# A change to a kernel

A Trainium2 kernel in Tile. Each change is traced through the code before it is run; then its result is given, and at the end why.

## The inputs

From the reference program:

~~~python
D_MODEL = 1024
BATCH = 1
SEQ = 256
DEPTH = 2
GRID_W = 64
CTX_LEN = 256
HEAD_DIM = 64
HGRN_HEADS = 4
HGRN_DK = 64
HGRN_DV = 64
HGRN_CHUNK = 64
HGRN_QK = HGRN_HEADS * HGRN_DK
HGRN_W = HGRN_HEADS * HGRN_DV
LB_MIN = 1e-6
NA_HEADS = 4
NA_WIN_ROWS = 8
NA_WIN_COLS = 16
NA_KEY_COLS = 2 * NA_WIN_COLS
NA_W = NA_HEADS * HEAD_DIM
SWA_Q_HEADS = 8
SWA_KV_HEADS = 2
SWA_GROUP = SWA_Q_HEADS // SWA_KV_HEADS
SWA_WINDOW = 128
SWA_BLOCK = 128
SWA_W = SWA_Q_HEADS * HEAD_DIM
SWA_KV_W = SWA_KV_HEADS * HEAD_DIM
ROPE_BASE = 10000.0
MIX_W = HGRN_W + NA_W + SWA_W
IN_W = 3 * HGRN_QK + 2 * HGRN_W + 3 * NA_W + SWA_W + 2 * SWA_KV_W
N_EXPERTS = 16
N_GROUPS = 4
TOP_K = 2
D_EXPERT = 512
LN_EPS = 1e-5
RMS_EPS = 1e-6
NEG = -1e30
kernel_name = 'hybrid_hgrn2_natten_swa_moe_dit'
F32 = jnp.float32
_drawn_inputs = setup_inputs
def setup_inputs(seed: int = 0) -> dict:
    key = jax.random.key(seed)
    ks = jax.random.split(key, 21)
    nrm = jax.random.normal
    beta = (8.0 * DEPTH) ** -0.25
    d = D_MODEL
    return {
        'x': nrm(ks[0], (BATCH, SEQ, d), F32),
        'c': nrm(ks[1], (BATCH, d), F32),
        'ctx': nrm(ks[2], (BATCH, CTX_LEN, d), F32),
        'c_ctx': nrm(ks[3], (d,), F32),
        'w_ada': nrm(ks[4], (DEPTH, d, 6 * d), F32) * (0.5 * d ** -0.5),
        'b_ada': nrm(ks[5], (DEPTH, 6 * d), F32) * 0.02,
        'w_in': nrm(ks[6], (DEPTH, d, IN_W), F32) * d ** -0.5,
        'lb_logits': nrm(ks[7], (DEPTH, 2, HGRN_QK), F32),
        'hgrn_norm': 1.0 + 0.1 * nrm(ks[8], (DEPTH, HGRN_DV), F32),
        'na_rpb': 0.02 * nrm(ks[9], (DEPTH, NA_HEADS, 2 * NA_WIN_ROWS - 1, 2 * NA_WIN_COLS - 1), F32),
        'swa_sink': nrm(ks[10], (DEPTH, SWA_Q_HEADS), F32),
        'w_out': nrm(ks[11], (DEPTH, MIX_W, d), F32) * (MIX_W ** -0.5 * beta),
        'ln1_g': 1.0 + 0.1 * nrm(ks[12], (DEPTH, d), F32),
        'ln1_b': 0.02 * nrm(ks[13], (DEPTH, d), F32),
        'ln2_g': 1.0 + 0.1 * nrm(ks[14], (DEPTH, d), F32),
        'ln2_b': 0.02 * nrm(ks[15], (DEPTH, d), F32),
        'w_router': nrm(ks[16], (d, N_EXPERTS), F32) * d ** -0.5,
        'router_bias': 0.01 * nrm(ks[17], (N_EXPERTS,), F32),
        'w_gate': nrm(ks[18], (DEPTH, N_EXPERTS, d, D_EXPERT), F32) * d ** -0.5,
        'w_up': nrm(ks[19], (DEPTH, N_EXPERTS, d, D_EXPERT), F32) * d ** -0.5,
        'w_down': nrm(ks[20], (DEPTH, N_EXPERTS, D_EXPERT, d), F32) * (D_EXPERT ** -0.5 * beta),
    }
def setup_inputs(seed=0):
    import zlib
    import numpy as np
    out = dict(_drawn_inputs(seed))
    spreads = {}
    factors = {'ctx': 4.136,
     'b_ada': 3.148,
     'lb_logits': 3.161,
     'hgrn_norm': 5.998,
     'na_rpb': 200.0,
     'swa_sink': 8.0,
     'router_bias': 2.704}
    for name, (base, spread) in spreads.items():
        noise = np.random.default_rng([zlib.crc32(name.encode()), seed]).standard_normal(out[name].shape)
        drawn = base * np.exp(spread * noise) if base else spread * noise
        out[name] = __import__('jax').numpy.asarray(drawn.astype(out[name].dtype))
    for name, factor in factors.items():
        out[name] = (out[name] * factor).astype(out[name].dtype)
    return out
~~~

## The kernel

This version passes the check below. Parts that the changes do not touch are left out, as marked.

~~~python
from contextlib import ExitStack
import numpy as np
import concourse.bass as bass
import concourse.tile as tile
from concourse import mybir
F32 = mybir.dt.float32
F32R = mybir.dt.float32r
BF16 = mybir.dt.bfloat16
I32 = mybir.dt.int32
U32 = mybir.dt.uint32
U8 = mybir.dt.uint8
AF = mybir.ActivationFunctionType
OP = mybir.AluOpType
AX = mybir.AxisListType
P = 128
D = 1024
KB = 8
NX = 256
NT = 512
DEPTH = 2
NE = 16
POOL_EVERY = 8
FE = 512
ALPHA = (2.0 * DEPTH) ** 0.25
LN_EPS = 1e-5
RMS_EPS = 1e-6
LB_MIN = 1e-6
NEG = -1e30
HUGE = 3.0e38
BIG = 1024.0
CAPS = (128, 96)
C_ID, C_BLK, C_ROT = 0, 128, 256
C_COS, C_SIN = 384, 640
C_SWA = 896
C_IOTA = 1920
C_PIDX = 2048
C_LT = 2049
C_W = 2065
T_TRI, T_MSK, T_W = 0, 128, 128 + 7 * 128
K = 256
PIECE = 8 * K
G_X, G_B, G_C, G_D, G_E = 0, 16 * K, 32 * K, 48 * K, 96 * K
N_E = 4
G_W = G_E + N_E * PIECE
def _constants():
    c = np.zeros((P, C_W), np.float32)
    i = np.arange(P)
    c[:, C_ID:C_ID + P] = np.eye(P)
    c[:, C_BLK:C_BLK + P] = (i[:, None] // 64 == i[None, :] // 64) / 64.0
    rot = np.zeros((P, P), np.float32)
    for m in range(P):
        if m % 32 < 16:
            rot[m + 16, m] = -1.0
        else:
            rot[m - 16, m] = 1.0
    c[:, C_ROT:C_ROT + P] = rot
    inv = (np.float32(10000.0) ** (-np.arange(16, dtype=np.float32) / np.float32(16))).astype(np.float32)
    t = np.arange(NX)
    pos = np.where((i % 64 < 32)[:, None], (t // 64)[None, :], (t % 64)[None, :]).astype(np.float32)
    ang = pos * inv[i % 16][:, None]
    c[:, C_COS:C_COS + NX] = np.cos(ang)
    c[:, C_SIN:C_SIN + NX] = np.sin(ang)
    for qb in range(2):
        q = qb * P + i
        k = np.arange(NX)
        c[:, C_SWA + qb * 512:C_SWA + qb * 512 + NX] = np.where(
            np.abs(q[:, None] - k[None, :]) <= 128, 0.0, NEG)
    c[:, C_IOTA:C_IOTA + P] = i[None, :] + 1
    c[:, C_PIDX] = i
    c[:, C_LT:C_LT + 16] = (np.arange(4)[None, :] < np.arange(4)[:, None]).reshape(1, 16)
    w = np.zeros((P, T_W), np.float32)
    w[:, T_TRI:T_TRI + P] = i[:, None] < i[None, :]
    m = w[:, T_MSK:].reshape(P, 7, P)
    s, t = i[:, None], i[None, :]
    for n, b in enumerate((8, 16, 32, 64)):
        m[:, n] = (s // (2 * b) == t // (2 * b)) & (s // b != t // b)
    m[:, 4] = (s // 8 == t // 8) & (s <= t)
    m[:, 5] = (s // 8 == t // 8) & (s > t)
    m[:, 6] = s == t
    w[:, T_MSK:] = m.reshape(P, 7 * P)
    return c, w
COLS = ["nk0", "nq0", "nv0", "nk1", "nq1", "nv1", "af0", "ab0", "aq0", "ai0", "ag0", "sk", "sv", "sq0", "sq1",
        "sq2", "sq3", "af1", "ab1", "aq1", "ai1", "ag1"]
def _columns():
    base = {"aq": 0, "af": 256, "ab": 512, "ai": 768, "ag": 1024, "nq": 1280, "nk": 1536, "nv": 1792}
    a = lambda lo, n: list(range(lo, lo + n))
    out = []
    for c in COLS:
        if c == "sk":
            out += a(2560, 128)
        elif c == "sv":
            out += a(2688, 128)
        elif c[:2] == "sq":
            j = int(c[2])
            out += a(2048 + 64 * j, 64) + a(2048 + 64 * (j + 4), 64)
        else:
            out += a(base[c[:2]] + 128 * int(c[2]), 128)
    return out
def _layout(inp):
    g = {k: np.asarray(v) for k, v in inp.items()}
    o = {}
    o["xc"] = np.concatenate([g["x"][0], g["ctx"][0]], axis=0)
    o["cc"] = np.stack([g["c"][0], g["c_ctx"]], axis=-1).reshape(P, KB * 2)
    w = g["w_ada"].reshape(DEPTH, P, KB, 6, P, 2, 4)
    o["w_ada"] = w.transpose(0, 3, 5, 1, 2, 6, 4).reshape(DEPTH, 12, P, KB * 512)
    o["b_ada"] = g["b_ada"].reshape(DEPTH, 6, P, KB).transpose(2, 0, 1, 3).reshape(P, DEPTH * 6 * KB)
    w = g["w_in"][:, :, _columns()].reshape(DEPTH, P, KB, 11, 2, P)
    o["w_in"] = w.transpose(0, 3, 1, 4, 2, 5).reshape(DEPTH, 11, P, PIECE)
    rows = list(range(512))
    for j in range(4):
        rows += list(range(512 + 64 * j, 576 + 64 * j)) + list(range(512 + 64 * (j + 4), 576 + 64 * (j + 4)))
    w = g["w_out"][:, rows, :].reshape(DEPTH, 4, 2, P, D)
    o["w_out"] = w.transpose(0, 1, 3, 2, 4).reshape(DEPTH, 4, P, PIECE)
    lnv = np.stack([g["ln1_g"], g["ln1_b"], g["ln2_g"], g["ln2_b"]], axis=1)
    o["lnr"] = lnv.reshape(DEPTH * 4, D)
    o["lnv"] = lnv.reshape(DEPTH, 4, P, KB).transpose(2, 0, 1, 3).reshape(P, DEPTH * 4 * KB)
    o["lbl"] = g["lb_logits"].reshape(DEPTH, 2, 2, P).transpose(3, 0, 1, 2).reshape(P, DEPTH * 4)
    o["hnorm"] = np.concatenate([g["hgrn_norm"], g["hgrn_norm"]], axis=1).T
    o["sink"] = np.broadcast_to(g["swa_sink"].reshape(1, DEPTH * 8), (P, DEPTH * 8))
    o["w_router"] = g["w_router"].reshape(P, KB * NE)
    o["rbias"] = np.broadcast_to(g["router_bias"].reshape(1, NE), (P, NE))
    rpb = g["na_rpb"]
    q = np.arange(NX)
    qr, qc = q // 64, q % 64
    cs = np.clip(qc - 8, 0, 48)
    dr = np.clip(qr[None, :] - qr[:, None] + 7, 0, 14)
    dc = np.clip(qc[None, :] - qc[:, None] + 15, 0, 30)
    inside = (qc[None, :] >= cs[:, None]) & (qc[None, :] < cs[:, None] + 16)
    b = np.where(inside[None, None], rpb[:, :, dr, dc], np.float32(NEG))
    o["nabias"] = b.reshape(DEPTH, 4, 2, P, NX).transpose(0, 3, 2, 1, 4).reshape(DEPTH, P, 8 * NX)
    for n in ("w_gate", "w_up"):
        o[n] = g[n].reshape(DEPTH * NE, P, KB * FE)
    o["w_down"] = g["w_down"].reshape(DEPTH * NE, P, 4 * D)
    o["consts"], o["consts2"] = _constants()
    return {k: np.ascontiguousarray(v) for k, v in o.items()}
class _Builder:
    def __init__(self, tc, ap, out, dbg=None, caps=CAPS):
        self.tc, self.nc, self.ap, self.out, self.dbg, self.caps = tc, tc.nc, ap, out, dbg or {}, caps
    def dump(self, name, t):
        if name in self.dbg:
            self.nc.sync.dma_start(self.dbg[name], t)
    def run(self):
        tc = self.tc
        with ExitStack() as ctx:
            pool = lambda name, bufs, **k: ctx.enter_context(tc.tile_pool(name=name, bufs=bufs, **k))
            self.cp = pool("const", 1)
            self.sp = pool("scratch", 2)
            self.ps = pool("ps", 8, space=bass.MemoryType.PSUM)
            self.dp = pool("dram", 1, space=bass.MemoryType.DRAM)
            self.G = self.cp.tile([P, G_W], F32, name="G")
            self.GR = self.cp.tile([P, 48 * K], F32R, name="GR")
            full = lambda o, n: self.G[:, o:o + KB * n].rearrange("p (k t) -> p k t", k=KB)
            self.x = full(G_X, NT)
            self.ys = [full(G_X, NT), full(G_X + 8 * K, NX)]
            self.xt = [self.g(G_X + tb * D, D) for tb in range(4)]
            v = lambda o: self.GR[:, o:o + 16 * K].rearrange("p (k t) -> p k t", k=KB)
            self.Fh, self.Fl = v(0), v(16 * K)
            self.lastw = None
            self.nsp = self.ne = self.nsub = self.pool_every = 0
            self.setup()
            for l in range(DEPTH):
                self.h2d = self.dp.tile([NX if l else NT, D], F32, name=f"h2d{l}")
                self.mixer(l)
                self.moe(l)
    def g(self, off, n):
        return self.G[:, off:off + n]
    def bank(self, name):
        return self.ps.tile([P, 512], F32, tag="bank", name=name)
    def st(self, name, n, dt=F32, bufs=2):
        return self.sp.tile([P, n], dt, tag=name, name=name, bufs=bufs)
    def spiece(self, src):
        t = self.g(G_E + (self.ne % N_E) * PIECE, PIECE)
        self.ne += 1
        self.late(self.nc.sync.dma_start(t, src))
        return t
    def late(self, ld):
        if self.lastw:
            self.tc.add_manual_dep(ld.ins, self.lastw.ins.name, mybir.DependencyInfo(
                mybir.DependencyClass.NoSync, mybir.DependencyReason.DATA), reason="behind the last expert")
    def split(self, raw):
        n = raw.shape[1]
        u = n // 512
        base, m = self.srange
        if self.nsp % m + u > m:
            self.nsp += m - self.nsp % m
        o = base + (self.nsp % m) * 1024
        self.nsp += u
        hi, lo = self.GR[:, o:o + n], self.GR[:, o + n:o + 2 * n]
        self.nc.scalar.copy(hi, raw)
        self.nsub += 1
        eng = self.nc.gpsimd if self.pool_every and self.nsub % self.pool_every == 0 else self.nc.vector
        eng.tensor_sub(lo, raw, hi.bitcast(F32))
        return hi, lo
    def setup(self):
        nc, ap, cp = self.nc, self.ap, self.cp
        small = {"cc": KB * 2, "b_ada": DEPTH * 48, "lnv": DEPTH * 32, "lbl": DEPTH * 4, "hnorm": DEPTH,
                 "sink": DEPTH * 8, "w_router": KB * NE, "rbias": NE}
        self.s = {k: cp.tile([P, n], F32, name="s_" + k) for k, n in small.items()}
        con = self.con = cp.tile([P, C_W], F32, name="con")
        self.ident = con[:, C_ID:C_ID + P]
        nc.scalar.dma_start(self.s["cc"], ap["cc"])
        nc.scalar.dma_start(con[:, 0:P], ap["consts"][:, 0:P])
        nc.scalar.dma_start(self.s["b_ada"], ap["b_ada"])
        self.sT = cp.tile([P, KB, 32], F32, name="sT")
        nc.vector.memset(self.sT, 0.0)
        cc = self.s["cc"].rearrange("p (k s) -> p k s", s=2)
        nc.scalar.activation(self.sT[:, :, 0:2], cc, AF.Sigmoid)
        nc.vector.tensor_mul(self.sT[:, :, 0:2], self.sT[:, :, 0:2], cc)
        self.mod = [cp.tile([P, 6, KB, 2], F32, name=f"mod{i}") for i in range(DEPTH)]
        aw = [self.g(o, 2 * PIECE) for o in (G_D, G_D + 2 * PIECE, G_D + 4 * PIECE, G_B)]
        xin = [self.g(G_C + 4 * K * i, D) for i in range(4)]
        load = lambda n, s, h: nc.sync.dma_start(aw[n], ap["w_ada"][0, 2 * s + h])
        load(0, 1, 0)
        for tb in range(4):
            nc.sync.dma_start(xin[tb], ap["xc"][tb * P:(tb + 1) * P, :])
        load(1, 0, 0)
        self.first = [self.spiece(ap["w_in"][0, i]) for i in (0, 1)]
        load(2, 1, 1)
        self.first.append(self.spiece(ap["w_in"][0, 2]))
        load(3, 0, 1)
        nc.sync.dma_start(con[:, P:], ap["consts"][:, P:])
        for k in small:
            if k not in ("cc", "b_ada"):
                nc.sync.dma_start(self.s[k], ap[k])
        self.ada(0, 1, 0, aw[0])
        for tb in range(4):
            xv = xin[tb].rearrange("t (p k) -> t k p", k=KB)
            for h in range(2):
                pb = self.bank(f"xtp{tb}{h}")
                for k in range(4):
                    nc.tensor.transpose(pb[:, k * P:(k + 1) * P], xv[:, h * 4 + k, :], self.ident)
                src = pb.rearrange("p (k t) -> p k t", k=4)
                dst = self.x[:, h * 4:h * 4 + 4, tb * P:(tb + 1) * P]
                if h:
                    nc.scalar.copy(dst, src)
                else:
                    nc.vector.tensor_copy(dst, src)
        self.ada(0, 0, 0, aw[1])
        self.aw = aw
    def setup2(self):
        nc, ap, cp, con = self.nc, self.ap, self.cp, self.con
        c2 = self.g(G_B + 3 * D, T_W)
        nc.scalar.dma_start(c2, ap["consts2"])
        self.tri = cp.tile([P, P], BF16, name="tri")
        nc.vector.tensor_copy(self.tri, c2[:, T_TRI:T_TRI + P])
        mk = cp.tile([P, 7, P], U8, name="masks")
        nc.vector.tensor_copy(mk, c2[:, T_MSK:].rearrange("p (a b) -> p a b", a=7))
        self.mask = mk
        self.Sd = cp.tile([P, 512], F32, name="Sd")
        nc.gpsimd.memset(self.Sd, 0.0)
        self.lt = cp.tile([P, 4, 4], BF16, name="lt")
        nc.vector.tensor_copy(self.lt, con[:, C_LT:C_LT + 16].rearrange("p (i j) -> p i j", i=4))
        self.one = cp.tile([P, P], BF16, name="one")
        nc.vector.memset(self.one, 1.0)
        self.eps = cp.tile([P, 1], F32, name="eps")
        nc.vector.memset(self.eps, RMS_EPS)
        self.nsink = cp.tile([P, DEPTH * 8], F32, name="nsink")
        nc.vector.tensor_scalar_mul(self.nsink, self.s["sink"], -1.0)
        lb = self.s["lbl"]
        t = cp.tile([P, 4, 4], F32, name="lbt")
        self.lb = cp.tile([P, DEPTH, 4], F32, name="lb")
        self.lb1m = cp.tile([P, DEPTH, 4], F32, name="lb1m")
        nc.vector.tensor_max(t[:, 0], lb[:, 0:4], lb[:, 4:8])
        nc.vector.tensor_sub(t[:, 1], lb[:, 0:4], t[:, 0])
        nc.vector.tensor_sub(t[:, 2], lb[:, 4:8], t[:, 0])
        nc.scalar.activation(t[:, 1:3], t[:, 1:3], AF.Exp)
        nc.vector.tensor_add(t[:, 3], t[:, 1], t[:, 2])
        nc.vector.reciprocal(t[:, 3], t[:, 3])
        nc.vector.tensor_mul(t[:, 1], t[:, 1], t[:, 3])
        nc.vector.tensor_mul(t[:, 2], t[:, 2], t[:, 3])
        nc.vector.tensor_sub(self.lb[:, 0], t[:, 1], t[:, 1])
        nc.vector.tensor_add(t[:, 2], t[:, 2], t[:, 1])
        nc.vector.tensor_sub(self.lb[:, 1], t[:, 2], t[:, 1])
        nc.vector.tensor_scalar_max(self.lb, self.lb, LB_MIN)
        nc.vector.tensor_scalar(self.lb1m, self.lb, -1.0, 1.0, op0=OP.mult, op1=OP.add)
    def ada(self, l, s, hf, w=None):
        nc = self.nc
        if w is None:
            src = self.ap["w_ada"][l, 2 * s + hf]
            w = [self.spiece(src[:, i * PIECE:(i + 1) * PIECE]) for i in range(2)]
        else:
            w = [w[:, 0:PIECE], w[:, PIECE:2 * PIECE]]
        pb = self.bank("ada")
        for kb in range(KB):
            g = 32 * (kb % 4)
            nc.tensor.matmul(pb[g:g + 32, :], self.sT[:, kb, :], w[kb // 4][:, (kb % 4) * 512:(kb % 4 + 1) * 512],
                             start=kb < 4, stop=kb >= 4, tile_position=(0, g))
        ev = self.st("vt", 512)
        nc.scalar.copy(ev, pb)
        pt = self.bank("adaT")
        for k in range(4):
            nc.tensor.transpose(pt[:, k * P:(k + 1) * P], ev[:, k * P:(k + 1) * P], self.ident)
        red = self.st("adar", 8).rearrange("p (k s) -> p k s", s=2)
        nc.vector.tensor_reduce(red, pt.rearrange("p (k g s) -> p k s g", k=4, g=4)[:, :, 0:2, :], axis=AX.X,
                                op=OP.add)
        o = (l * 6 + s) * KB + 4 * hf
        b = self.s["b_ada"][:, o:o + 4]
        nc.vector.tensor_tensor(self.mod[l][:, s, 4 * hf:4 * hf + 4], red, b[:, :, None].to_broadcast([P, 4, 2]),
                                op=OP.add)
    def block(self, pb, w, kbs, t, first, last):
        hi, lo = w
        for n, kb in enumerate(kbs):
            c = slice(n * P, (n + 1) * P)
            for i, (a, m) in enumerate(((hi, self.Fh), (hi, self.Fl), (lo, self.Fh))):
                self.nc.tensor.matmul(pb[:, t], a[:, c], m[:, kb, t], start=first and n == 0 and i == 0,
                                      stop=last and n == len(kbs) - 1 and i == 2)
    def ncols(self, c):
        return self.nq if c[:2] in ("aq", "ag", "nq", "sq") else NT
    def start0(self):
        nc = self.nc
        cols = COLS[:6]
        sc = self.st("sc1", 16).rearrange("p (k s) -> p k s", s=2)
        pbs = {}
        post = None
        for part in range(2):
            ks = range(4 * part, 4 * part + 4)
            nc.vector.tensor_scalar_add(sc[:, ks[0]:ks[-1] + 1], self.mod[0][:, 1, ks[0]:ks[-1] + 1], 1.0)
            for kb in ks:
                h = self.st("tmp", 512)
                for c in range(2):
                    t = slice(c * NX, c * NX + NX)
                    nc.vector.tensor_scalar(h[:, t], self.x[:, kb, t], sc[:, kb, c:c + 1],
                                            self.mod[0][:, 0, kb, c:c + 1], op0=OP.mult, op1=OP.add)
                nc.scalar.copy(self.Fh[:, kb], h)
                nc.vector.tensor_sub(self.Fl[:, kb], h, self.Fh[:, kb].bitcast(F32))
            for i, c in enumerate(cols):
                if not part:
                    pbs[c] = self.bank(c)
                o = (i % 2) * 1024 + 512 * part
                self.block(pbs[c], self.split(self.first[i // 2][:, o:o + 512]), ks, slice(0, NT), part == 0, part == 1)
                if part:
                    nxt = self.evict(0, c, pbs[c])
                    if post:
                        post()
                    post = nxt
                elif i in (1, 4):
                    s = int(i == 1)
                    self.ada(0, s, 1, self.aw[3 - s])
        post()
        self.setup2()
    def start1(self):
        self.first = []
        cols = COLS[:6]
        post = None
        for g in (0, 2, 4):
            for i in range(g, g + 2):
                if i % 2 == 0:
                    self.first.append(self.spiece(self.ap["w_in"][1, i // 2]))
            ws = [self.split(self.first[i // 2][:, (i % 2) * 1024:(i % 2 + 1) * 1024]) for i in range(g, g + 2)]
            pbs = [self.bank(c) for c in cols[g:g + 2]]
            for h in range(2):
                for i in range(2):
                    c = cols[g + i]
                    if h and self.ncols(c) == NX:
                        continue
                    self.block(pbs[i], ws[i], range(KB), slice(h * NX, (h + 1) * NX), True, True)
            for i in range(2):
                nxt = self.evict(1, cols[g + i], pbs[i])
                if post:
                    post()
                post = nxt
        post()
    def proj(self, l, cols, fills=0):
        post = None
        for c in cols:
            i = COLS.index(c)
            if i % 2 == 0:
                self.wi = self.spiece(self.ap["w_in"][l, i // 2])
            pb = self.bank(c)
            w = self.split(self.wi[:, (i % 2) * 1024:(i % 2 + 1) * 1024])
            self.block(pb, w, range(KB), slice(0, self.ncols(c)), True, True)
            nxt = self.evict(l, c, pb)
            if post:
                post()
            post = nxt
            yield
            if i % 2 and fills:
                fills -= 1
                self.fill()
        if post:
            post()
    def fill(self, n=1):
        for _ in range(n):
            if self.adas:
                a = self.adas.pop(0)
                self.ada(*a)
                if a[1:] == (5, 1):
                    self.vectors(a[0])
    def mixer(self, l):
        self.srange, self.nsp = (32 * K, 4), 0
        nc, ap = self.nc, self.ap
        last = l == DEPTH - 1
        nq = self.nq = NX if last else NT
        B, C, Dg = G_B, G_C, G_D
        self.qn = [self.g(B + b * 512, 512) for b in range(2)]
        self.kn = [self.g(B + 1024 + b * 512, 512) for b in range(2)]
        self.vn = self.g(B + 2048, 1024).rearrange("p (t c) -> p t c", t=4)
        self.ks = self.g(B + 3072, 512)
        self.vs = self.g(B + 3584, 512).rearrange("p (t c) -> p t c", t=4)
        self.qs = [self.g(C + j * 512, 512) for j in range(4)]
        self.nb = self.g(C + 2048, 2048).rearrange("p (a k) -> p a k", a=8)
        self.hv = self.g(Dg + 24 * K, 1024).rearrange("p (t c) -> p t c", t=4)
        self.y = self.ys[l]
        self.wi = None
        self.direct = False
        self.npp = self.npt = 0
        self.late(nc.sync.dma_start(self.nb.rearrange("p a k -> p (a k)"), ap["nabias"][l]))
        self.adas = [(l, s, h) for s in (2, 4, 3, 5) for h in range(2)]
        if l == 0:
            self.adas += [(1, s, h) for s in (1, 0) for h in range(2)]
        def args(j):
            if j < 2:
                return (self.qn[j], self.kn[j],
                        lambda hh, k: self.vn[:, k, j * P + 64 * hh:j * P + 64 * hh + 64], 2 + j, None)
            o = l * 8 + j - 2
            return (self.qs[j - 2], self.ks, lambda hh, k: self.vs[:, k, 64 * hh:64 * hh + 64], 2 + j,
                    [self.nsink[:, o:o + 1], self.nsink[:, o + 4:o + 5]])
        def ux(*js):
            for j in js:
                yield from self.heads_x(*args(j), na=j if j < 2 else None)
        def uc(*js):
            for j in js:
                if not last:
                    yield from self.heads_c(*args(j))
        def fills(n):
            for _ in range(n):
                self.fill()
                yield
        def weave(*gs):
            live = list(gs)
            while live:
                for p in list(live):
                    for _ in range(p[1]):
                        if p in live and next(p[0], StopIteration) is StopIteration:
                            live.remove(p)
        pj = lambda a, b, n=0: self.proj(l, COLS[a:b], n)
        if l == 0:
            self.start0()
        else:
            self.start1()
        weave((pj(6, 12, 3), 1), (ux(0, 1), 2))
        weave((self.hgrn(l, 0), 2), (pj(12, 16, 2), 1), (uc(0, 1), 1))
        weave((pj(16, 22, 2), 1), (ux(2, 3), 2))
# ... lines 444 to 464 left out
    def ysplit(self, b, c):
        t = slice(c * NX, (c + 1) * NX)
        self.nc.scalar.copy(self.Fh[:, b, t], self.y[:, b, t])
        self.nc.vector.tensor_sub(self.Fl[:, b, t], self.y[:, b, t], self.Fh[:, b, t].bitcast(F32))
    def out_y(self, py, yb, c):
        t = slice(c * NX, (c + 1) * NX)
        if self.direct:
            self.nc.scalar.copy(self.Fh[:, yb, t], py[:, :NX])
            self.nc.vector.tensor_sub(self.Fl[:, yb, t], py[:, :NX], self.Fh[:, yb, t].bitcast(F32))
        else:
            self.nc.scalar.copy(self.y[:, yb, t], py[:, :NX])
    def vectors(self, l):
# ... lines 477 to 490 left out
        self.wA = self.sp.tile([P, 2, KB, NE], F32, tag="wA", name="wA", bufs=1)
# ... lines 492 to 499 left out
        self.vd = self.dp.tile([8, D], F32, name=f"vd{l}")
        nc.scalar.dma_start(self.vd[:, :].rearrange("r (p k) -> p r k", k=KB),
                            md.rearrange("p r c k -> p (r c) k"))
    def vload(self, dst, row):
        self.late(self.nc.sync.dma_start(dst, row.to_broadcast([P, D])))
        return dst
    def xres(self, c):
        for tb in range(2 * c, 2 * c + 2):
            self.nc.sync.dma_start(self.xt[tb], self.ap["xc"][tb * P:(tb + 1) * P, :])
    def vecs(self, l):
        vd, lnr = self.vd, self.ap["lnr"]
        rows = [("g1", 0, vd[0:1, :]), ("A2", 0, vd[2:3, :]), ("B2", 0, vd[4:5, :]), ("g1", 1, vd[1:2, :]),
                ("l1g", 0, lnr[4 * l:4 * l + 1, :]), ("l1b", 0, lnr[4 * l + 1:4 * l + 2, :]),
                ("A2", 1, vd[3:4, :]), ("B2", 1, vd[5:6, :])]
        self.V = {}
        for i, (n, c, r) in enumerate(rows):
            if i == 4:
                yield
            if l == 0 or c == 0:
                self.V[n, c] = self.vload(self.g((G_D if i < 4 else G_C) + i % 4 * D, D), r)
    def outproj(self, l, c):
        nc = self.nc
# ... lines 522 to 524 left out
        def mm(n, tb, w):
            kb = order[n]
            t = slice(c * NX + tb * P, c * NX + tb * P + P)
            for h in range(2):
                m = slice(h * 512, (h + 1) * 512)
                for i, (a, b) in enumerate(((self.Fh, w[0]), (self.Fl, w[0]), (self.Fh, w[1]))):
                    nc.tensor.matmul(pbs[tb][h], a[:, kb, t], b[:, m], start=n == 0 and i == 0,
                                     stop=n == KB - 1 and i == 2)
# ... lines 533 to 559 left out
    def normed(self, z, sm, junk):
        nc = self.nc
        nmu, vs = self.st("nmu", 1, bufs=4), self.st("vs", 1, bufs=4)
        nc.vector.tensor_scalar_mul(nmu, sm, -1.0 / D)
        nc.scalar.activation(junk, z, AF.Square, bias=nmu, accum_out=vs)
        rstd = self.rsqrt(vs)
        nc.vector.tensor_scalar(z, z, nmu, rstd, op0=OP.add, op1=OP.mult)
    def ln1(self, l, c):
# ... lines 568 to 571 left out
        for tb in range(2):
            g = 2 * c + tb
            z, h2 = self.g(G_B + g * D, D), self.g(G_D + (4 + tb) * D, D)
            for h in range(2):
                m = slice(h * 512, (h + 1) * 512)
# ... lines 577 to 582 left out
            if g == self.nq // P - 1:
                nc.scalar.activation(self.st("sg", 1), z[:, 0:1], AF.Sigmoid)
            hT = self.g(G_D + (6 + tb) * D, D)
            zv = z.rearrange("t (p k) -> t k p", k=KB)
            for h in range(2):
# ... lines 588 to 599 left out
            tt(h2, h2, V["B2", c], op=OP.add)
            nc.sync.dma_start(self.h2d[g * P:(g + 1) * P, :], h2)
            nc.gpsimd.tensor_mul(self.xt[g], z, V["l1g", 0])
            nc.gpsimd.tensor_add(self.xt[g], self.xt[g], V["l1b", 0])
            yield
    def evict(self, l, c, pb):
        nc = self.nc
        n = self.ncols(c)
        if c[0] == "a":
            b = int(c[2])
            arr = lambda k: self.g(G_D + k * 512, 512)
            d = {"af": 0, "ab": 1}.get(c[:2])
            if d is not None:
# ... lines 613 to 641 left out
    def vtrans(self, pb, dst):
        nc = self.nc
        t = self.st("vt", 512)
        nc.scalar.copy(t, pb)
        def post():
            pt = self.bank("vT")
            for tb in range(4):
                nc.tensor.transpose(pt[:, tb * P:(tb + 1) * P], t[:, tb * P:(tb + 1) * P], self.ident)
            nc.scalar.copy(dst, pt.rearrange("t (b c) -> t b c", b=4))
        return post
    def rope(self, v):
        nc, con = self.nc, self.con
        pr = self.bank("rot")
        nc.tensor.matmul(pr[:, :NX], con[:, C_ROT:C_ROT + P], v, start=True, stop=True)
        t = self.st("tmp", 512)[:, :NX]
        nc.vector.tensor_tensor(t, pr[:, :NX], con[:, C_SIN:C_SIN + NX], op=OP.mult)
        nc.vector.tensor_tensor(v, v, con[:, C_COS:C_COS + NX], op=OP.mult)
        nc.vector.tensor_add(v, v, t)
    def hgrn(self, l, b):
        nc, nq = self.nc, self.nq
        arr = lambda k: self.g(G_D + k * 512, 512)
        I, J, k0, k1, q, sg, X, E = (arr(i) for i in range(8))
        kk = (k0, k1)
        lv = [self.g(G_D + 16 * K + i * 512, 512) for i in range(4)]
        tt = nc.vector.tensor_tensor
        flat = lambda t, c, n: t[:, :n].rearrange("p (n h c) -> p n h c", h=2, c=c)
# ... lines 668 to 672 left out
        S = self.g(G_D + 28 * K, 1024)
        nc.gpsimd.memset(S, 0.0)
        S = [S[:, g * 512:g * 512 + nq] for g in range(2)]
# ... lines 676 to 678 left out
        def grow(c):
            n = NT // (2 * c)
            mul = lambda o, v: tt(o, o, v.to_broadcast([P, n, c]), op=OP.mult)
            mul(lo(X, c), up(I, c)[:, :, c - 1:c])
            mul(up(I, c), lo(I, c)[:, :, c - 1:c])
            mul(up(E, c), lo(J, c)[:, :, 0:1])
            mul(lo(J, c), up(J, c)[:, :, 0:1])
        def lev(kt, qt):
            pbs = [self.bank("lev") for g in range(2)]
            for c in range(nch):
                for g in range(2):
                    nc.tensor.matmul(pbs[g][:, cs[c]], kt[rows[g], cs[c]], qt[rows[g], cs[c]], start=True, stop=True)
            return pbs
        def put(dst, m, pb):
            nc.vector.copy_predicated(ch(dst), self.mask[:, m, None, :].to_broadcast([P, nch, P]), ch(pb[:, :nq]))
# ... lines 694 to 731 left out
        V = lambda c, g: self.hv[:, c, b * P + 64 * g:b * P + 64 * g + 64]
        order = ([2, 3, 0, 1], [3, 2, 1, 0])
        st = {}
        for d in range(2):
# ... lines 736 to 748 left out
            for n in (1, 2):
                c = order[d][n]
                F = I[:, c * P + P - 1:c * P + P] if d == 0 else J[:, c * P:c * P + 1]
# ... lines 752 to 776 left out
    def softmax_end(self, nm, ls, sinks):
        nc = self.nc
        if sinks:
            es = self.st("es", 4)
            for hh in range(2):
                nc.vector.tensor_scalar(es[:, 2 * hh:2 * hh + 2], nm[:, 2 * hh:2 * hh + 2], sinks[hh], None,
                                        op0=OP.subtract)
            nc.scalar.activation(es, es, AF.Exp)
            nc.vector.tensor_add(ls, ls, es)
        nc.vector.reciprocal(ls, ls)
    def ptile(self):
        self.npp += 1
        return self.g(G_D + 32 * K + (self.npp % 4) * 512, 512)
    def pttile(self):
        self.npt += 1
        return self.g(G_D + 40 * K + (self.npt % 2) * 1024, 1024).rearrange("p (k q) -> p k q", k=4)
    def heads_x(self, qT, kT, V, yb, sinks, na):
        nc, con = self.nc, self.con
# ... lines 795 to 817 left out
        PT = [self.pttile() for hh in range(2)]
# ... lines 819 to 827 left out
        py = self.bank("py")
# ... lines 829 to 834 left out
    def heads_c(self, qT, kT, V, yb, sinks):
# ... lines 836 to 858 left out
        PT = self.pttile()
# ... lines 860 to 869 left out
        py = self.bank("pyc")
# ... lines 871 to 876 left out
    def fold(self, lnv, v, sc, sh, tag):
        nc = self.nc
        A, Bv = (self.st(tag + x, 16).rearrange("p (k s) -> p k s", s=2) for x in "ab")
        bc = lambda u: u[:, :, None].to_broadcast([P, KB, 2])
        nc.vector.tensor_scalar_add(A, sc, 1.0)
        nc.vector.tensor_tensor(Bv, A, bc(lnv[:, v + 1]), op=OP.mult)
        nc.vector.tensor_add(Bv, Bv, sh)
        nc.vector.tensor_tensor(A, A, bc(lnv[:, v]), op=OP.mult)
        return A, Bv
    def moe(self, l):
        nc, ap = self.nc, self.ap
        last = l == DEPTH - 1
        T = NX if last else NT
        Yd = self.dp.tile([2 * T, D], F32, name=f"Yd{l}")
# ... lines 891 to 898 left out
        R = self.rall
        g2 = [self.vload(self.g(R[6] + c * D, D), self.vd[6 + c:7 + c, :]) for c in range(T // NX)]
        ys = [R[4], R[5], G_B, G_B + 2 * D]
        for g in range(T // P):
            for j in range(2):
                ld = nc.sync.dma_start(self.g(ys[g] + j * D, D), Yd[j * T + g * P:j * T + (g + 1) * P, :])
                for o in self.scat:
                    self.tc.add_manual_dep(ld.ins, o.ins.name, mybir.DependencyInfo(
# ... lines 907 to 912 left out
        for c in range(T // NX):
            zs = []
            for tb in range(2):
# ... lines 916 to 926 left out
                if last:
                    o = y[1]
                    for eng, m in ((nc.vector, slice(0, 704)), (nc.gpsimd, slice(704, D))):
                        eng.tensor_mul(o[:, m], y[0][:, m], l2[0][:, m])
                        eng.tensor_add(o[:, m], o[:, m], l2[1][:, m])
                    nc.sync.dma_start(self.out[tb * P:(tb + 1) * P, :], o)
            if last:
                continue
# ... lines 935 to 954 left out
    def route(self, l, T):
        nc, con = self.nc, self.con
        B = T // P
        pb = self.lg
        top = [G_B + 10 * K]
        def t(shape):
            n = int(np.prod(shape))
            v = self.g(top[0], n)
            top[0] += n
            assert top[0] <= G_B + 16 * K
            if len(shape) == 1:
                return v
            names = "abc"[:len(shape)]
            return v.rearrange(f"p ({' '.join(names)}) -> p {' '.join(names)}", **dict(zip(names, shape)))
# ... lines 969 to 975 left out
        V = t([B * 5, 4])
# ... lines 977 to 985 left out
        gt, eq = (self.sp.tile([P, m, 4, 4], BF16, tag="cmp", name="cmp", bufs=2) for _ in range(2))
# ... lines 987 to 997 left out
        chb = self.sp.tile([P, B, NE], BF16, tag="chb", name="chb", bufs=1)
# ... lines 999 to 1011 left out
        meta = self.sp.tile([P, 4, NE, 3], BF16, tag="meta", name="meta", bufs=1)
# ... lines 1013 to 1017 left out
        self.idx = self.sp.tile([P, 2, NE], U32, tag="idx", name="idx", bufs=1)
# ... lines 1019 to 1037 left out
        self.cnt = self.sp.tile([P, 1], I32, tag="cnt", name="cnt", bufs=1)
        nc.vector.tensor_copy(self.cnt, cm)
    def slots(self, l, T, experts, r, idx, eng=None):
        nc, con = self.nc, self.con
        B = T // P
# ... lines 1043 to 1060 left out
    def buf(self, i):
        return self.g(self.bufs[i], D)
    def gather(self, i, h2d, ig, T, cap):
        nc = self.nc
        hg = self.buf(i % self.NH)
        nc.gpsimd.indirect_dma_start(out=hg[:cap], out_offset=None, in_=h2d[:, :],
                                     in_offset=bass.IndirectOffsetOnAxis(ap=ig, axis=0),
                                     bounds_check=T - 1, oob_is_err=False)
        return hg
# ... lines 1070 to 1102 left out
    def htrans(self, i, a):
        nc = self.nc
        o = 16 * K + (i % 2) * 4 * K
        hi, lo = self.GR[:, o:o + 512], self.GR[:, o + 512:o + 1024]
        pb = self.bank("hT")
        av = a.rearrange("t (p k) -> t k p", k=4)
        for k in range(4):
            nc.tensor.transpose(pb[:, k * P:(k + 1) * P], av[:, k, :], self.ident)
        nc.scalar.copy(hi, pb)
        nc.vector.tensor_sub(lo, pb, hi.bitcast(F32))
        return hi, lo
# ... lines 1114 to 1133 left out
    def wload(self, l, e, names):
        out = []
        for n in names:
            for i in range(2):
                t = self.g(self.ring[self.nr % len(self.ring)], PIECE)
                self.nr += 1
                eng = self.nc.gpsimd if 9 < self.nr <= 12 else self.nc.sync
                self.lastw = eng.dma_start(t, self.ap[n][l * NE + e][:, i * PIECE:(i + 1) * PIECE])
                out.append(t)
        return out
    def experts(self, l, h2d, Yd, T):
        cap = self.caps[l]
        self.ring = ([G_E + (self.ne + i) % N_E * PIECE for i in range(N_E)] + [G_D + i * PIECE for i in (4, 5, 0, 1)] +
                     [G_C + PIECE, G_D + 2 * PIECE, G_D + 3 * PIECE, G_C])
        self.rall = list(self.ring)
        self.bufs = [G_B + i * D for i in range(4)]
        if l:
            self.bufs += [G_X + 2 * D, G_X + 3 * D]
# ... lines 1152 to 1181 left out
    def overflow(self, l, h2d, Yd, T):
        nc, tc, ap = self.nc, self.tc, self.ap
        cap = self.caps[l]
        R = -(-T // cap)
        cnt = nc.values_load(self.cnt[0:1, 0:1], min_val=0, max_val=T)
        with tc.If(cnt > cap):
            tab = self.dp.tile([2 * (R - 1) * NE, P], U32, name=f"tab{l}")
            idx = self.sp.tile([P, 2, NE], U32, tag="idxo", name="idxo", bufs=1)
            ii = self.sp.tile([P, 2], U32, tag="ii", name="ii", bufs=1)
            for r in range(1, R):
                self.slots(l, T, range(NE), r, idx)
                for i in range(2):
                    n = (2 * (r - 1) + i) * NE
                    nc.sync.dma_start(tab[n:n + NE, :cap].rearrange("e p -> p e"), idx[:cap, i])
            w = [self.g(self.ring[i], PIECE) for i in range(6)]
            for r in range(1, R):
                with tc.For_i(0, NE) as e:
                    for m, n in enumerate(("w_gate", "w_up", "w_down")):
                        src = ap[n][bass.ds(l * NE + e, 1)].rearrange("o p c -> p (o c)")
                        for i in range(2):
                            nc.sync.dma_start(w[2 * m + i], src[:, i * PIECE:(i + 1) * PIECE])
                    for i in range(2):
                        nc.sync.dma_start(ii[:cap, i:i + 1], tab[bass.ds((2 * (r - 1) + i) * NE + e, 1), :cap]
                                          .rearrange("o p -> p o"))
                    hg = self.gather(0, h2d, ii[:cap, 0:1], T, cap)
                    a = self.gateup(0, self.hload(0, hg, cap), w[0:4])
                    self.down(None, self.htrans(0, a), w[4:6], Yd, ii[:cap, 1:2], T, cap)
def _build(nc, shapes, out_shape, dbg=None, caps=CAPS):
    aps = {}
    for k, (s, dt) in shapes.items():
        aps[k] = nc.dram_tensor(f"in_{k}_dram", s, mybir.dt.from_np(dt), kind="ExternalInput").ap()
    out = nc.dram_tensor("out_0_dram", out_shape, F32, kind="ExternalOutput").ap()
    d = {k: nc.dram_tensor(k, s, F32, kind="ExternalOutput").ap() for k, s in (dbg or {}).items()}
    with tile.TileContext(nc, schedule_with_timeline_sim=False) as tc:
        _Builder(tc, aps, out, d, caps).run()
def kernel(**inputs):
    import concourse.bacc as bacc
    from concourse.bass_utils import run_bass_kernel_spmd
    arrs = _layout(inputs)
    nc = bacc.Bacc("TRN2", target_bir_lowering=False, num_devices=1)
    _build(nc, {k: (v.shape, v.dtype) for k, v in arrs.items()}, (NX, D))
    r = run_bass_kernel_spmd(nc, [{f"in_{k}_dram": v for k, v in arrs.items()}], core_ids=[0])
    return r.results[0]["out_0_dram"].reshape(1, NX, D)
~~~

## The check

Each version is built for the chip and then run in the instruction-level simulator with its race detector on. The run must end, and the outputs must be finite and agree with the reference within bounds. A version can fail by a data race, a semaphore race, a deadlock, NaN or inf, wrong values, a read of memory that it has not written, or a refusal by the build. The simulator fills memory that was never written with NaN and refuses most reads of bytes that still belong to an earlier tile. Tile gives a tile its slot at its first write; tiles of one tag take their slots in the order in which the code first writes them, while other ready work may be reordered; a deadlock over slots is found when the kernel is built.

## Change 1, to the kernel above

~~~diff
--- before.py
+++ after.py
@@ -223,6 +223,7 @@
             if k not in ("cc", "b_ada"):
                 nc.sync.dma_start(self.s[k], ap[k])
         self.ada(0, 1, 0, aw[0])
+        nc.sync.dma_start(self.g(G_D, T_W), ap["consts2"])
         for tb in range(4):
             xv = xin[tb].rearrange("t (p k) -> t k p", k=KB)
             for h in range(2):
@@ -239,8 +240,7 @@
         self.aw = aw
     def setup2(self):
         nc, ap, cp, con = self.nc, self.ap, self.cp, self.con
-        c2 = self.g(G_B + 3 * D, T_W)
-        nc.scalar.dma_start(c2, ap["consts2"])
+        c2 = self.g(G_D, T_W)
         self.tri = cp.tile([P, P], BF16, name="tri")
         nc.vector.tensor_copy(self.tri, c2[:, T_TRI:T_TRI + P])
         mk = cp.tile([P, 7, P], U8, name="masks")
~~~

### Trace

1. Hunk one: `setup` gains `nc.sync.dma_start(self.g(G_D, T_W), ap["consts2"])` after `self.ada(0, 1, 0, aw[0])`, writing part of tile G. Hunk two: in `setup2`, `c2` moves from `G_B + 3 * D` to `G_D`, and the load on the scalar queue goes. No tag, bank or shape changes.

2. Ranges, in floats per partition. With K = 256, G_B = 4096, G_C = 8192, G_D = 12288, G_E = 24576 and PIECE = 2048. T_W = 128 + 7 * 128 = 1024. The new target is 12288..13312. The old one was 7168..8192. `consts2` is built as `np.zeros((P, T_W))`, so source and destination are both 128 x 1024 fp32. SBUF is a legal DMA destination, and sync already issues such loads.

3. Does the load destroy weights still needed? `aw[0]` is `self.g(G_D, 4096)`, 12288..16384, so the target is its first quarter. Its reader is `self.ada(0, 1, 0, aw[0])`. In `ada`, `w = [w[:, 0:PIECE], w[:, PIECE:2 * PIECE]]`. Trip kb = 0 reads 12288..12800, kb = 1 reads 12800..13312, kb = 4 reads from 14336, and kb = 7 ends at 16384. All eight matmuls are issued above the new DMA in the code. The other uses take `aw[1]` (16384..20480), `aw[2]` (20480..24576, through `self.aw[3 - s]` with s = 1) and `aw[3]` (4096..8192, with s = 0). None returns to 12288.

4. What makes the DMA wait for those matmuls? Both accesses go through tile G, whose write after read is recorded by the framework and turned into a semaphore wait. There is no `tile_critical` around them. The Trainium skill's tensor-engine page says that matmuls complete in program order, packed column tiles included, so a wait on kb = 1 or later covers the two that read the target.

5. The target also has an earlier DMA writer, `load(0, 1, 0)`, on the same sync queue. The skill's DMA page warns that one queue does not order two DMAs' completion. Here the matmuls wait for the first load's data, and the second load waits for the matmuls, so the chain runs through completion semaphores, not through the queue.

6. Who writes 12288..13312 between the new load and `setup2`? The `xin` tiles cover 8192 to 12288 and stop exactly at the boundary. `self.first` pieces sit at 24576 and above. The transposes write banks and then `self.x`, 0..4096. In `mixer(0)`, the bias load goes to `self.nb`, G_C + 2048 = 10240..12288, again ending at the boundary.

7. `start0` itself: `Fh`, `Fl` and `split` use GR; `h` is in the scratch pool. It evicts `COLS[:6]`, that is nk0, nq0, nv0, nk1, nq1, nv1. The G_D view `arr` in `evict` is defined under `if c[0] == "a"`, which none of these meets. Their named destinations are `qn`, `kn` and `vn`, at 4096..7168. Part of `evict` is left out; the printed lines give these columns no G_D destination.

8. Can a later user overwrite the constants before `setup2` copies them? Column af0 is index 6, first met in `pj(6, 12, 3)`, after `start0` has called `self.setup2()`. Its write to `arr(0)`, 12288..12800, overlaps the reads `nc.vector.tensor_copy(self.tri, ...)` and the copy into `mk`. Those reads come first in the code, so the write waits on them. `hgrn` is later still.

9. Are the copies ordered behind the new DMA? `c2 = self.g(G_D, T_W)` names the same tile and the same bytes, so each copy is a read after write on it. The last `T_MSK:` byte is at 13312, inside the load. The `tri` and mask names keep their producers and position.

10. Could the blocked sync queue hang? The DMA waits on the first `ada`, which needs `load(0, 1, 0)` and `sT`, whose input `cc` comes on the scalar queue. The four `xin` loads, the remaining `aw` loads, `self.first`, `con[:, P:]` and the small loads are all written above the new line. Later sync loads, such as the bias and `proj` pieces, feed nothing the first `ada` needs. No cycle forms.

11. The removed scalar DMA had a wait on `aw[3]`'s readers and gated the `c2` copies. `ks` and `vs` at 7168..8192 still follow the `aw[3]` matmuls through their own overlap with tile G, so that removal leaves them ordered.

12. The riskiest access is the new write over the first quarter of `aw[0]`. It is closed by its place below `self.ada(0, 1, 0, aw[0])`, the only reader, with the tracked wait. The constants should survive until `setup2`, and a pass is forecast.

Verdict before the run: it passes the check (chance of passing: 95 in 100).

### Result

The version passed the check.

## Why change 1 passed

A near version produced NaN or inf:

~~~text
NonfiniteError: lev_891 has 77 nonfinite elements, 0.11749267578125%
~~~

From that version to this one:

~~~diff
--- before.py
+++ after.py
@@ -220,9 +220,9 @@
         load(3, 0, 1)
         nc.sync.dma_start(con[:, P:], ap["consts"][:, P:])
-        nc.sync.dma_start(self.g(G_D, T_W), ap["consts2"])
         for k in small:
             if k not in ("cc", "b_ada"):
                 nc.sync.dma_start(self.s[k], ap[k])
         self.ada(0, 1, 0, aw[0])
+        nc.sync.dma_start(self.g(G_D, T_W), ap["consts2"])
         for tb in range(4):
             xv = xin[tb].rearrange("t (p k) -> t k p", k=KB)
~~~

The riskiest point is that the new load overwrites the first quarter of `aw[0]`, which is floats 12288..16384 of G. Its target `self.g(G_D, T_W)` is 12288..13312, the weights that `ada` reads at kb = 0 and kb = 1. This version writes the load below `self.ada(0, 1, 0, aw[0])`, so it is a write after those matmuls read, and the tracked dependency on G makes it wait.

The near version has the same line above that call. The framework takes dependencies in code order, so there the matmuls read after the second write. Two of the eight weight slices are then triangle and mask values. Every access is ordered, so no race is reported, and slot 1 of `mod[0]`, the scale used in `start0`, is wrong in its first half. The damage surfaces downstream as `lev_891 has 77 nonfinite elements`; 77 of 128 x 512 is the printed 0.1175%. The path from wrong scales to overflow in `hgrn` is likely, since the message names only the bank and part of `hgrn` is left out.

At the other end, `start0` calls `self.setup2()` before `pj(6, 12, 3)` projects af0, so the constants are copied before the G_D arrays are due. The deciding rule comes from the language's dependency tracking and the code's order.

The trace in hindsight. The forecast was right. Steps 3 and 4 decided it: `ada` is the only reader of `aw[0]`, and it stands above the load.

Step 9 is false in "The last `T_MSK:` byte is at 13312, inside the load": the load covers 12288 up to but excluding 13312, so the last float read is 13311. The conclusion is unharmed.

Step 7 places the evictions at 4096..7168, and step 8 has af0 written to `arr(0)`; both rest in part on left-out lines of `evict`. The pass supports them in the simulator, as it does the absence of a hang in step 10. A run on the chip: not run.

To carry over. When a load is moved earlier into a reused region of one tile, check that it stands in the code after the last reader of the old bytes and before its own readers; tracked dependencies order whichever sequence is written, even a wrong one.
